# A change to a kernel

A Trainium2 kernel in raw Bass. Each change is traced through the code before it is run; then its result is given, and at the end why.

## The inputs

From the reference program:

~~~python
D_MODEL = 1024
BATCH = 1
SEQ = 2048
DEPTH = 1
MEM_LEN = 256
SB_HEADS = 4
SB_HEAD_DIM = 128
SB_WIDTH = SB_HEADS * SB_HEAD_DIM
Q_BLOCK = 128
POOL_WINDOWS = (2, 4, 8, 16)
POOL_GROUPS = 4
POOL_GROUP_DIM = 128
POOL_WIDTH = POOL_GROUPS * POOL_GROUP_DIM
LRU_BLOCKS = 8
LRU_BLOCK_DIM = 64
LRU_WIDTH = LRU_BLOCKS * LRU_BLOCK_DIM
CONV_WIDTH = 4
LRU_C = 8.0
XA_HEADS = 4
XA_HEAD_DIM = 128
XA_WIDTH = XA_HEADS * XA_HEAD_DIM
N_BRANCH = 4
BRANCH_WIDTH = 512
DN_ALPHA = (2 * DEPTH) ** 0.25
DN_BETA = (8 * DEPTH) ** -0.25
LN_EPS = 1e-5
SPLIT_SIZES = (SB_WIDTH, SB_WIDTH, SB_WIDTH, SB_WIDTH, POOL_WIDTH, POOL_WIDTH, LRU_WIDTH, LRU_WIDTH, XA_WIDTH, XA_WIDTH, N_BRANCH * D_MODEL)
IN_WIDTH = 10 * 512 + N_BRANCH * D_MODEL
kernel_name = 'hybrid_stickbreak_pool_rglru_memxattn'
_drawn_inputs = setup_inputs
def setup_inputs(seed: int = 0) -> dict:
    key = jax.random.key(seed)
    ks = jax.random.split(key, 20)
    f32 = jnp.float32
    nrm = lambda k, shape, fan_in, mult=1.0: jax.random.normal(k, shape, f32) * (fan_in ** -0.5) * mult
    x = jax.random.normal(ks[0], (BATCH, SEQ, D_MODEL), f32)
    mem = jax.random.normal(ks[1], (BATCH, MEM_LEN, D_MODEL), f32)
    w_in = nrm(ks[2], (DEPTH, D_MODEL, IN_WIDTH), D_MODEL)
    w_pool = nrm(ks[3], (DEPTH, POOL_GROUPS, POOL_GROUP_DIM, POOL_GROUP_DIM), POOL_GROUP_DIM)
    pool_scale = 1.0 + 0.02 * jax.random.normal(ks[4], (DEPTH, POOL_WIDTH), f32)
    conv_w = nrm(ks[5], (DEPTH, CONV_WIDTH, LRU_WIDTH), CONV_WIDTH)
    conv_b = 0.01 * jax.random.normal(ks[6], (DEPTH, LRU_WIDTH), f32)
    w_rg = nrm(ks[7], (DEPTH, LRU_BLOCKS, LRU_BLOCK_DIM, LRU_BLOCK_DIM), LRU_BLOCK_DIM)
    b_rg = 0.01 * jax.random.normal(ks[8], (DEPTH, LRU_WIDTH), f32)
    w_ig = nrm(ks[9], (DEPTH, LRU_BLOCKS, LRU_BLOCK_DIM, LRU_BLOCK_DIM), LRU_BLOCK_DIM)
    b_ig = 0.01 * jax.random.normal(ks[10], (DEPTH, LRU_WIDTH), f32)
    a_c = jax.random.uniform(ks[11], (DEPTH, LRU_WIDTH), f32, minval=0.9, maxval=0.999)
    sig = a_c ** (1.0 / LRU_C)
    lru_L = jnp.log(sig) - jnp.log1p(-sig)
    w_mem_kv = nrm(ks[12], (DEPTH, D_MODEL, 2 * XA_WIDTH), D_MODEL)
    w_branch = nrm(ks[13], (DEPTH, N_BRANCH, BRANCH_WIDTH, D_MODEL), BRANCH_WIDTH, DN_BETA)
    w_out = nrm(ks[14], (DEPTH, D_MODEL, D_MODEL), D_MODEL, DN_BETA)
    ln_g = 1.0 + 0.02 * jax.random.normal(ks[15], (DEPTH, D_MODEL), f32)
    ln_b = 0.02 * jax.random.normal(ks[16], (DEPTH, D_MODEL), f32)
    return {'x': x, 'mem': mem, 'w_in': w_in, 'w_pool': w_pool, 'pool_scale': pool_scale,
            'conv_w': conv_w, 'conv_b': conv_b, 'w_rg': w_rg, 'b_rg': b_rg, 'w_ig': w_ig, 'b_ig': b_ig,
            'lru_L': lru_L, 'w_mem_kv': w_mem_kv, 'w_branch': w_branch, 'w_out': w_out,
            'ln_g': ln_g, 'ln_b': ln_b}
def setup_inputs(seed=0):
    import zlib
    import numpy as np
    out = dict(_drawn_inputs(seed))
    spreads = {}
    factors = {'mem': 6.048,
     'pool_scale': 200.0,
     'conv_b': 200.0,
     'b_rg': 200.0,
     'b_ig': 200.0,
     'w_mem_kv': 5.701,
     'ln_g': 23.431,
     'ln_b': 23.421,
     'conv_w': 25.984,
     'w_rg': 64.0,
     'w_ig': 37.592,
     'lru_L': 44.536}
    for name, (base, spread) in spreads.items():
        noise = np.random.default_rng([zlib.crc32(name.encode()), seed]).standard_normal(out[name].shape)
        drawn = base * np.exp(spread * noise) if base else spread * noise
        out[name] = __import__('jax').numpy.asarray(drawn.astype(out[name].dtype))
    for name, factor in factors.items():
        out[name] = (out[name] * factor).astype(out[name].dtype)
    return out
~~~

## The kernel

This version passes the check below. Parts that the changes do not touch are left out, as marked.

~~~python
from contextlib import ExitStack
import concourse.bass as bass
from concourse import mybir
F32 = mybir.dt.float32
F32R = mybir.dt.float32r
ALU = mybir.AluOpType
ACT = mybir.ActivationFunctionType
AX_X = mybir.AxisListType.X
P = 128
SEQ = 2048
D = 1024
MEM = 256
HALVES = 2
T = SEQ // HALVES
C = 512
NC = T // C
KD = D // P
HEADS = 4
KB = HEADS
NB = 4
FT = D // P
TB = T // P
# ... lines 23 to 26 left out
TAPS = 4
# ... lines 28 to 31 left out
ROOT_DOWN = 2.0 ** -50
# ... lines 33 to 37 left out
P_TAPS, P_CB, P_BR, P_BI, P_NSP, P_SCALE = 0, 4, 5, 6, 7, 8
P_ALL = 9
POOL_OUT = [(g + 1) % 2 for g in range(4)]
def wait_if(engine, semaphore, count):
    if not (isinstance(count, int) and count <= 0):
        engine.wait_ge(semaphore, count)
def each(engine, first_too, n, body):
    if first_too:
        body(0)
    with engine.Fori(1 if first_too else 0, n) as i:
        body(i)
# ... lines 49 to 57 left out
def build(nc, xt, xrow, memt, w8, w4, wgate, wpool, prm, cst, ln_g, ln_b, out):
    with ExitStack() as ctx:
        base = (nc.sbuf_base + 31) // 32 * 32
        def at(name, offset, shape, dt=F32):
            return nc.alloc_sbuf_tensor_at(name, [P] + shape, dt, offset=base + offset)
        def sem(name):
            return ctx.enter_context(nc.semaphore(name))
        KIB = 1024
        XH = at("XH", 0, [KD, T], F32R)
        XL = at("XL", 32 * KIB, [KD, T], F32R)
        YH = at("YH", 64 * KIB, [KB, T], F32R)
        YL = at("YL", 80 * KIB, [KB, T], F32R)
        RAW = [at(f"RAW{i}", (96 + 4 * i) * KIB, [KD, P]) for i in range(2)]
        WH = [at(f"WH{i}", (104 + 4 * i) * KIB, [KD, P], F32R) for i in range(2)]
        WL = [at(f"WL{i}", (112 + 4 * i) * KIB, [KD, P], F32R) for i in range(2)]
# ... lines 73 to 79 stand in the diff
        DIAG = at("DIAG", RC + 1536, [P])
        COUNT = at("COUNT", RC + 2048, [len(WINDOWS), HALO])
        PRM = at("PRM", RC + 2304, [KB, P_ALL])
        GP = at("GP", RC + 2464, [P_ALL])
        HSTATE = at("HSTATE", RC + 2528, [KB])
        LHALO = at("LHALO", RC + 2560, [KB, 4])
        PHALO = at("PHALO", RC + 2624, [KB, HALO])
        SM = at("SM", RC + 2880, [32])
        SM2 = at("SM2", RC + 3008, [64])
# ... lines 89 to 106 left out
        V = at("V", R2 + 24 * KIB, [SEQ // P, P])
        SG = at("SG", R2 + 32 * KIB, [T])
        GT = [at(f"GT{i}", R2 + (32 + 4 * i) * KIB, [T]) for i in range(2)]
        PU = at("PU", R2, [HALO + T])
        PS = [at(f"PS{i}", R2 + (i + 1) * (HALO + T) * 4, [HALO + T]) for i in range(2)]
        p0 = R2 + 3 * (HALO + T) * 4
        PLH = at("PLH", p0, [T], F32R)
        PLL = at("PLL", p0 + 4 * KIB, [T], F32R)
        PG = at("PG", p0 + 8 * KIB, [T])
# ... lines 116 to 134 stand in the diff
        VM = at("VM", R2 + 14 * KIB, [MEM // P, P])
        AG = at("AG", R2 + 8 * KIB, [T])
        PR = [at(f"PR{c}", R2 + (16 + 4 * c) * KIB, [C // P, MEM]) for c in range(NC)]
        PT = [at(f"PT{c}", R2 + (24 + 4 * c) * KIB, [MEM // P, C]) for c in range(NC)]
        MH = [at(f"MH{i}", (16 + 4 * i) * KIB, [KD, P], F32R) for i in range(2)]
        ML = [at(f"ML{i}", (24 + 4 * i) * KIB, [KD, P], F32R) for i in range(2)]
        LNG = at("LNG", 48 * KIB, [D])
        LNB = at("LNB", 52 * KIB, [D])
# ... lines 143 to 151 left out
        PJ = [[bank(f"PJ{p}{c}") for c in range(NC)] for p in range(2)]
        Z = [bank(f"Z{i}") for i in range(2)]
        ACC = bank("ACC")
        OB = bank("OB")
        BR = [[Z[0], Z[1]], [ACC, OB]]
        ZB = [Z[0], Z[1], PJ[1][0], PJ[1][1]]
        ROWS = PJ[0] + Z + PJ[1] + [ACC, OB]
        w_raw = [sem(f"w_raw{i}") for i in range(2)]
        w_hi, w_lo = sem("w_hi"), sem("w_lo")
        tile_done = sem("tile_done")
        pj_free = sem("pj_free")
        b_raw = [sem(f"b_raw{i}") for i in range(2)]
        b_hi, b_lo, branch_done = sem("b_hi"), sem("b_lo"), sem("branch_done")
        c_in, c_made = sem("c_in"), sem("c_made")
        m_in, m_hi, m_lo = sem("m_in"), sem("m_hi"), sem("m_lo")
        mk_hi, mk_kept = sem("mk_hi"), sem("mk_kept")
        x_in, x_hi, x_lo = [sem(f"x_in{i}") for i in range(XP)], sem("x_hi"), sem("x_lo")
        q_hi, k_hi, v_t, v_tr, v_blk = sem("q_hi"), sem("k_hi"), sem("v_t"), sem("v_tr"), sem("v_blk")
        sb_sig = sem("sb_sig")
        kv_back, kv_kept = sem("kv_back"), sem("kv_kept")
        z_done, e_step, p_done, p_masked = sem("z_done"), sem("e_step"), sem("p_done"), sem("p_masked")
        m_done, p_hi, p_lo = sem("m_done"), sem("p_hi"), sem("p_lo")
        acc_done, arg_done, w_done, w_masked = sem("acc_done"), sem("arg_done"), sem("w_done"), sem("w_masked")
        pv_done = sem("pv_done")
        y_f, y_hi, y_lo = sem("y_f"), sem("y_hi"), sem("y_lo")
        gate_sig, gated, merged = sem("gate_sig"), sem("gated"), sem("merged")
        pw_in, pw_hi, pw_lo = sem("pw_in"), sem("pw_hi"), sem("pw_lo")
# ... lines 179 to 185 stand in the diff
        tr_done, pt_done, xo_done = sem("tr_done"), sem("pt_done"), sem("xo_done")
        part_done, part_free = sem("part_done"), sem("part_free")
        mt_hi, mt_lo = sem("mt_hi"), sem("mt_lo")
        xr_in = [sem(f"xr_in{i}") for i in range(TB)]
        ln_in, std_done = sem("ln_in"), sem("std_done")
        o_ready, o_out = sem("o_ready"), sem("o_out")
        small, xc_f, l_var, xm_step, var_done, zeroed, stat_done = (sem("small"), sem("xc_f"), sem("l_var"), sem("xm_step"),
                                                         sem("var_done"), sem("zeroed"), sem("stat_done"))
# ... lines 194 to 196 left out
        def first_tile(half, phase=0):
            return MEM_TILES + half * PER_HALF + phase
        M0, POOL0, M1, LRU0, M2, XA0, M3, WO0 = 16, 24, 32, 40, 48, 56, 64, 72
        PIECES = [(0, 6), (6, KD)]
        SPLITS = 2 * TB + 1
        Y_HALF = NB * KB * NC
        block = ctx.enter_context(nc.Block())
        @block.sync
        def _(sp):
# ... lines 206 to 213 left out
            sp.dma_start(PRM[:], prm).then_inc(c_in, 16)
# ... lines 215 to 224 left out
            for half in range(HALVES):
# ... lines 226 to 231 left out
                for n in range(NB):
                    at0 = (M0, M1, M2, M3)[n]
                    def pair_of_tiles(i, half=half):
                        for p in range(2):
                            load_w8(half, at0 + 2 * i + p, p)
                            f = 2 * i + p
                            wait_if(sp, b_lo, (half * NB + n) * FT + f - 1)
# ... lines 239 to 247 left out
                sp.wait_ge(y_lo, (half + 1) * Y_HALF)
                sp.wait_ge(branch_done, (half + 1) * NB * FT)
# ... lines 250 to 252 left out
                sp.wait_ge(tile_done, first_tile(half, WO0))
# ... lines 254 to 257 left out
                if half + 1 < HALVES:
                    for k in range(2):
                        load_w8(half + 1, k, k)
                    sp.wait_ge(part_done, TB * (half + 1))
                    for j in range(XP):
                        load_x(half + 1, j)
                for t in range(TB):
                    g = half * TB + t
                    sp.wait_ge(o_ready, g + 1)
                    sp.dma_start(out[g * P:(g + 1) * P, :], RES[t][:]).then_inc(o_out, 16)
# ... lines 268 to 274 stand in the diff
                    pe.wait_ge(pj_free, tile - 1)
# ... lines 276 to 281 stand in the diff
                                                  start=(k == 0 and n == 0), stop=(k == KD - 1 and n == 2))
                mm.then_inc(tile_done, 1)
            pe.wait_ge(c_made, 5)
            pe.wait_ge(m_lo, 1)
            for h in range(HEADS):
                p = h % 2
                pe.wait_ge(w_lo, h + 1)
                if h >= 2:
                    pe.wait_ge(pj_free, h - 1)
# ... lines 291 to 294 left out
                mm.then_inc(tile_done, 1)
            for h in range(HEADS):
                p = h % 2
                pe.wait_ge(w_lo, HEADS + h + 1)
                pe.wait_ge(pj_free, HEADS + h - 1)
# ... lines 300 to 305 left out
                mm.then_inc(tile_done, 1)
            def scores(half, h, s):
                s0 = half * HEADS * NS[0] + h * NS[half]
                c, b, a, first, end, diag = STEPS[half][s]
                if s == 0:
                    pe.wait_ge(pj_free, first_tile(half) + 4 * h + 2)
# ... lines 312 to 315 left out
                if s == EARLY:
                    pe.wait_ge(pj_free, first_tile(half) + 4 * h + 4)
# ... lines 318 to 324 left out
            def attention(half, h):
# ... lines 326 to 328 left out
                pe.wait_ge(pj_free, first_tile(half) + 4 * h + 4)
                wait_if(pe, arg_done, s0)
                wait_if(pe, y_f, half * Y_HALF + h * NC)
# ... lines 332 to 336 left out
                for s in range(EARLY, ns + USE):
# ... lines 338 to 352 left out
                    if r >= 0:
# ... lines 354 to 358 left out
                        if first:
                            wait_if(pe, y_f, half * Y_HALF + h * NC + c)
                        nc.tensor.matmul(OB[:, a:C], V[:, b, :], W[r % 2][:, a:C], start=first, stop=end,
                                         skip_group_check=True).then_inc(pv_done, 1)
                    r = s - SUMS
                    if 0 <= r < ns:
                        c, b, a, first, end, diag = steps[r]
                        if not end:
                            pe.wait_ge(arg_done, s0 + r + 1)
                            nc.tensor.matmul(ACC[:, a:C], CARRY[:], PHI[r % 4][:, a:C], start=False, stop=False,
# ... lines 369 to 395 stand in the diff
                    product(0, pair, x_parts=XP * half)
                    product(1, pair)
                    product(0, pair + 1)
                    for s in range(EARLY):
                        scores(half, h, s)
                    product(1, pair + 1)
                    attention(half, h)
                each(pe, half == 0, HEADS, head)
                merge(half, 0)
                for g in range(HEADS):
# ... lines 406 to 410 left out
                    pe.wait_ge(y_f, half * Y_HALF + (KB + g) * NC)
                    for n, (w, u) in enumerate(((WPH, PLH), (WPH, PLL), (WPL, PLH))):
                        for c in range(NC):
                            mm = nc.tensor.matmul(Z[c][:], w[:, g, :], u[:, c * C:(c + 1) * C], start=n == 0,
                                                  stop=n == 2)
                    mm.then_inc(mix_done, 1)
                merge(half, 1)
                def tile(g, half=half):
                    pair = first_tile(half, LRU0) // 2 + g
                    product(0, pair)
# ... lines 421 to 427 stand in the diff
                                mm = nc.tensor.matmul(BR[r][c][:], w[:, r, :], u[:, c * C:(c + 1) * C],
                                                      start=n == 0, stop=n == 2)
                        mm.then_inc(gates_done, 1)
                each(pe, half == 0, HEADS, tile)
                merge(half, 2)
                def turned_use(hh):
                    pe.wait_ge(pt_done, 2 * NC * hh)
# ... lines 435 to 440 left out
                def head(h, half=half):
# ... lines 442 to 447 left out
                    pe.wait_ge(pj_free, 2 * pair + 1)
                    for c in range(NC):
                        if c:
                            pe.wait_ge(y_f, half * Y_HALF + (3 * KB + h) * NC)
# ... lines 452 to 471 left out
                for part in range(2):
                    pe.wait_ge(w_lo, tile0 + 4 * (part + 1))
                    wo_h, wo_l = WO[part]
                    for t in range(TB):
                        split = half * SPLITS + part * TB + t + 2
                        if part:
                            pe.wait_ge(part_free, half * TB + t + 1)
                        else:
                            pe.wait_ge(pj_free, tile0 if t >= 4 else tile0 - 1)
# ... lines 481 to 490 left out
        def _(act):
# ... lines 492 to 538 left out
            def merge(half, n):
                tile0 = first_tile(half, (M0, M1, M2, M3)[n])
                g0 = (half * NB + n) * FT
                def pair(i, last):
                    for p in range(2):
                        f = 2 * i + p
                        if last and n == NB - 1 and p:
                            act.wait_ge(xo_done, (half + 1) * HEADS * NC)
                            act.wait_ge(y_lo, (half + 1) * Y_HALF)
                            for j in range(4):
                                split_out(half, j)
                        act.wait_ge(tile_done, tile0 + f + 1)
                        wait_if(act, merged, g0 + f - 1)
                        for c in range(NC):
                            nc.scalar.activation(GT[p][:, c * C:(c + 1) * C], PJ[p][c][:],
                                                 ACT.Sigmoid).then_inc(gate_sig, 1)
                        if not (last and n == NB - 1):
                            split_w(tile0 // 2 + i + 1, p)
                        if not last:
                            split_b(g0 // 2 + i + 1, p)
                table(SET_SIGMOID)
                split_b(g0 // 2, 0)
                split_b(g0 // 2, 1)
                if n == 0:
                    act.wait_ge(y_lo, half * Y_HALF + KB * NC)
                def pair_of_tiles(i, half=half):
                    pair(i, False)
                each(act, half == 0 and n == 0, FT // 2 - 1, pair_of_tiles)
                pair(FT // 2 - 1, True)
# ... lines 568 to 602 left out
            for half in range(HALVES):
# ... lines 604 to 606 left out
                def head(h, half=half):
# ... lines 608 to 613 left out
                    if half:
# ... lines 615 to 618 left out
                        act.dma_start(V[:, 0:TB, :].rearrange("p b d -> p (b d)"),
                                      v_keep[bass.ds(h, 1)].rearrange("o p n -> (o p) n")).then_inc(kv_back, 16)
                    act.wait_ge(tile_done, 2 * pair + 1)
                    for c in range(NC):
                        nc.scalar.mul(QH[:, c * C:(c + 1) * C], PJ[0][c][:], SCALE).then_inc(q_hi, 1)
                    split_w(pair + 1, 0)
                    act.wait_ge(tile_done, 2 * pair + 2)
                    for c in range(NC):
                        nc.scalar.copy(KH[:, half * T + c * C:half * T + (c + 1) * C], PJ[1][c][:]).then_inc(k_hi, 1)
                    split_w(pair + 1, 1)
                    table(SET_SIGMOID)
                    act.wait_ge(tile_done, 2 * pair + 3)
                    wait_if(act, y_lo, half * Y_HALF + NC * h)
                    for c in range(NC):
                        nc.scalar.activation(SG[:, c * C:(c + 1) * C], PJ[0][c][:], ACT.Sigmoid).then_inc(sb_sig, 1)
# ... lines 634 to 644 left out
                nc.scalar.copy(WPH[:], WPR[:]).then_inc(pw_hi, 1)
                for g in range(HEADS):
                    gg = half * HEADS + g
                    pair = first_tile(half, POOL0) // 2 + g
                    split_w(pair + 1, 0)
                    act.wait_ge(pl_f, gg + 1)
                    wait_if(act, mix_done, gg)
                    nc.scalar.copy(PLH[:], PS[POOL_OUT[g]][:, HALO:]).then_inc(pl_hi, 1)
                    act.wait_ge(tile_done, 2 * pair + 2)
                    act.wait_ge(y_lo, half * Y_HALF + (KB + g) * NC)
                    for c in range(NC):
# ... lines 656 to 680 stand in the diff
                    act.wait_ge(l_act, 9 * gg + 4)
                    nc.scalar.activation(LA[:], LR[:], ACT.Exp, scale=GP[:, P_NSP:P_NSP + 1]).then_inc(l_act, 1)
                    nc.scalar.activation(LT[:], LR[:], ACT.Tanh, scale=GP[:, P_NSP:P_NSP + 1]).then_inc(l_act, 1)
# ... lines 684 to 690 stand in the diff
                    pair = first_tile(half, XA0) // 2 + h
                    act.wait_ge(y_lo, half * Y_HALF + 3 * KB * NC)
                    wait_if(act, sc_done, 2 * NC * hh)
                    for i in range(2):
                        act.dma_start(KM[i][:].bitcast(F32), km_keep[bass.ds(h, 1), i].rearrange("o p n -> (o p) n")
                                      ).then_inc(km_back, 16)
                    act.wait_ge(tile_done, 2 * pair + 1)
                    for c in range(NC):
                        nc.scalar.mul(QH[:, c * C:(c + 1) * C], PJ[0][c][:], SCALE).then_inc(xq_hi, 1)
                    split_w(pair + 1, 0)
                    wait_if(act, xo_done, NC * hh)
                    act.dma_start(VM[:].rearrange("p m d -> p (m d)"),
                                  vm_keep[bass.ds(h, 1)].rearrange("o p n -> (o p) n")).then_inc(vm_back, 16)
# ... lines 704 to 713 left out
                    act.wait_ge(tile_done, 2 * pair + 2)
                    act.wait_ge(y_lo, half * Y_HALF + (3 * KB + h) * NC)
                    for c in range(NC):
                        nc.scalar.activation(AG[:, c * C:(c + 1) * C], PJ[1][c][:], ACT.Sigmoid).then_inc(x_sig, 1)
                    split_w(pair + 1, 1)
                each(act, half == 0, HEADS, head)
                merge(half, 3)
                tile0 = first_tile(half, WO0)
                act.wait_ge(tile_done, tile0)
                table(SET_SQRT)
                for s in range(2 * TB):
                    part, t = s // TB, s % TB
                    if s == 0:
                        for k, end in PIECES:
# ... lines 728 to 734 stand in the diff
                        split_out(half, 3 + s)
                    if half + 1 < HALVES and s == TB + 3:
                        for p in range(2):
                            act.wait_ge(w_raw[p], 8 * first_tile(half + 1) + 16)
                            nc.scalar.copy(WH[p][:], RAW[p][:]).then_inc(w_hi, 1)
                    if s > TB:
                        g = half * TB + t - 1
                        act.wait_ge(var_done, g + 1)
                        nc.scalar.activation(SM2[:, 16:17], SM2[:, 13:14], ACT.Sqrt).then_inc(std_done, 1)
                act.wait_ge(var_done, (half + 1) * TB)
                nc.scalar.activation(SM2[:, 16:17], SM2[:, 13:14], ACT.Sqrt).then_inc(std_done, 1)
        @block.vector
        def _(dve):
            chain = [0]
            def link(ins):
                chain[0] += 1
                ins.then_inc(small, 1)
                dve.wait_ge(small, chain[0])
            V_ = nc.vector
            def copy(dst, src):
                return V_.tensor_scalar(dst, src, 1.0, None, ALU.mult)
# ... lines 756 to 777 left out
            def rest_x(half, j):
                k = slice(j * KD // XP, (j + 1) * KD // XP)
                dve.wait_ge(x_hi, XP * half + j + 1)
                V_.tensor_tensor(XL[:, k, :], XRAW[:, k, :], XH[:, k, :].bitcast(F32), ALU.subtract).then_inc(x_lo, 1)
            dve.wait_ge(m_hi, 2)
            V_.tensor_tensor(MTL[:], MRAW[:], MTH[:].bitcast(F32), ALU.subtract).then_inc(m_lo, 1)
# ... lines 784 to 791 left out
            def merge(half, n):
                tile0 = first_tile(half, (M0, M1, M2, M3)[n])
                g0 = (half * NB + n) * FT
                def product(f, p):
                    dve.wait_ge(branch_done, g0 + f + 1)
                    dve.wait_ge(gate_sig, 2 * (g0 + f + 1))
                    for c in range(NC):
                        s = slice(c * C, (c + 1) * C)
                        mm = V_.tensor_tensor(GT[p][:, s], BR[p][c][:], GT[p][:, s], ALU.mult)
                    mm.then_inc(pj_free, 1)
                last = n == NB - 1
                with dve.Fori(0, FT // 2 - last) as i:
                    for p in range(2):
                        product(2 * i + p, p)
                if last:
                    product(FT - 2, 0)
                    for k in range(4):
                        rest_out(half, k)
                    product(FT - 1, 1)
# ... lines 811 to 816 left out
            def keep_y(half, n, h, c, src):
                dve.wait_ge(y_f, half * Y_HALF + (n * KB + h) * NC + c + 1)
                s = slice(c * C, (c + 1) * C)
                dst = YH[:, h, s] if isinstance(h, int) else YH[:, bass.ds(h, 1), s].rearrange("p o n -> p (o n)")
                copy(dst, src).then_inc(y_hi, 1)
# ... lines 822 to 863 left out
            for half in range(HALVES):
# ... lines 865 to 869 left out
                def head(h, half=half):
# ... lines 871 to 889 left out
                    mm.then_inc(pj_free, 1)
                    for s in range(EARLY):
                        softplus(half, h, s)
                    dve.wait_ge(tile_done, 2 * pair + 4)
# ... lines 894 to 896 left out
                    mm.then_inc(pj_free, 1)
# ... lines 898 to 900 left out
                for g in range(HEADS):
                    gg = half * HEADS + g
# ... lines 903 to 907 left out
                    dve.wait_ge(tile_done, 2 * pair + 1)
                    for c in range(NC):
                        mm = V_.tensor_copy(PU[:, HALO + c * C:HALO + (c + 1) * C], PJ[0][c][:])
                    mm.then_inc(pj_free, 1)
                    dve.wait_ge(pj_free, 2 * pair + 1)
                    if half == 0:
                        link(V_.tensor_copy(PHALO[:, g, :], PU[:, T:]))
                    wait_if(dve, pl_lo, gg)
# ... lines 916 to 927 left out
                    V_.scalar_tensor_tensor(dst[:, a:], cur[:, a:], 1.0 / WINDOWS[g], PU[:, a:], ALU.mult,
                                            ALU.subtract).then_inc(pl_f, 1)
                    for c in range(NC):
                        dve.wait_ge(p_sig, NC * gg + c + 1)
                        q = PG[:, c * C:(c + 1) * C]
                        mm = V_.tensor_tensor(q, PJ[1][c][:], q, ALU.mult)
                    mm.then_inc(pj_free, 1)
                    dve.wait_ge(mix_done, gg + 1)
                    dve.wait_ge(pj_free, 2 * pair + 2)
                    for c in range(NC):
                        q = PG[:, c * C:(c + 1) * C]
                        V_.scalar_tensor_tensor(q, Z[c][:], PRM[:, g, P_SCALE:P_SCALE + 1], q, ALU.mult, ALU.mult
# ... lines 940 to 996 stand in the diff
                    hh = half * HEADS + h
                    dve.wait_ge(pj_free, first_tile(half, XA0) + 2 * h + 2)
                    for c in range(NC):
                        dve.wait_ge(xo_done, NC * hh + c + 1)
                        q = AG[:, c * C:(c + 1) * C]
                        V_.tensor_tensor(q, BR[1][c][:], q, ALU.mult).then_inc(y_f, 1)
                    for c in range(NC):
                        keep_y(half, 3, h, c, AG[:, c * C:(c + 1) * C])
                def head(h, half=half):
# ... lines 1006 to 1012 left out
                    mm.then_inc(pj_free, 1)
# ... lines 1014 to 1016 left out
                    for c in range(NC):
                        m = 16 * c
                        for i in range(2):
                            dve.wait_ge(sc_done, 2 * (NC * hh + c) + i + 1)
                            V_.reduce_max(SM[:, m + 2 * i:m + 2 * i + 2],
                                          BR[c][i][:].rearrange("p (t m) -> p t m", t=2), AX_X).then_inc(xm_step, 1)
                        dve.wait_ge(xm_step, NX * hh + 2 * c + 2)
                        V_.tensor_scalar(SM[:, m + 4:m + 8], SM[:, m:m + 4], -1.0, None, ALU.mult).then_inc(mx_done, 1)
                    for c in range(NC):
# ... lines 1026 to 1029 left out
                        for t in range(C // P):
                            V_.tensor_scalar(PR[c][:, t, :], PR[c][:, t, :], SM[:, m + 12 + t:m + 13 + t], None,
                                             ALU.mult).then_inc(nm_done, 1)
# ... lines 1033 to 1036 left out
                    mm.then_inc(pj_free, 1)
                    for c in range(NC):
                        for m in range(MEM // P):
                            dve.wait_ge(tr_done, 2 * (NC * hh + c) + m + 1)
                            V_.tensor_copy(PT[c][:, m, :], BR[c][m][:]).then_inc(pt_done, 1)
# ... lines 1042 to 1078 left out
        def _(pool):
            G_ = nc.gpsimd
            def rest_w(pair, p):
                pool.wait_ge(w_hi, 2 * pair + p + 1)
                G_.tensor_tensor(WL[p][:], RAW[p][:], WH[p][:].bitcast(F32), ALU.subtract).then_inc(w_lo, 1)
# ... lines 1084 to 1086 left out
            def rest_y(half, n, h, c, src):
                pool.wait_ge(y_hi, half * Y_HALF + (n * KB + h) * NC + c + 1)
                s = slice(c * C, (c + 1) * C)
                if isinstance(h, int):
                    hi, lo = YH[:, h, s], YL[:, h, s]
                else:
                    hi, lo = (y[:, bass.ds(h, 1), s].rearrange("p o n -> p (o n)") for y in (YH, YL))
                G_.tensor_tensor(lo, src, hi.bitcast(F32), ALU.subtract).then_inc(y_lo, 1)
# ... lines 1095 to 1102 left out
            def merge(half, n):
                tile0 = first_tile(half, (M0, M1, M2, M3)[n])
                g0 = (half * NB + n) * FT
                def pair(i, last):
                    for p in range(2):
                        f = 2 * i + p
                        if not (last and n == NB - 1):
                            rest_w(tile0 // 2 + i + 1, p)
                        if not last:
                            rest_b(g0 // 2 + i + 1, p)
                        if last and n == NB - 1 and p:
                            rest_merged(half, 0, 0)
                        pool.wait_ge(pj_free, tile0 + f + 1)
                        wait_if(pool, merged, g0 + f)
                        d = MERGED[:, f, :] if isinstance(f, int) else \
                            MERGED[:, bass.ds(f, 1), :].rearrange("p o n -> p (o n)")
                        G_.tensor_tensor(d, d, GT[p][:], ALU.add).then_inc(merged, 1)
                rest_b(g0 // 2, 0)
                rest_b(g0 // 2, 1)
                if n == 0:
                    pool.wait_ge(pv_done, HEADS * (NS[0] + half * NS[1]))
                    G_.memset(MERGED[:], 0.0).then_inc(zeroed, 1)
                    pool.wait_ge(zeroed, half + 1)
                def pair_of_tiles(i, half=half):
                    pair(i, False)
                each(pool, half == 0 and n == 0, FT // 2 - 1, pair_of_tiles)
                pair(FT // 2 - 1, True)
            def rest_p(half, h, s):
# ... lines 1131 to 1133 left out
                G_.tensor_tensor(PLO[s % 4][:, a:C], PF[s % 2][:, a:C], PHI[s % 4][:, a:C].bitcast(F32),
                                 ALU.subtract).then_inc(p_lo, 1)
            def attention(half, h):
                steps, ns = STEPS[half], NS[half]
                s0 = half * HEADS * NS[0] + h * ns
                for s in range(EARLY, ns + USE):
                    r = s - SUMS
                    if 0 <= r < ns and steps[r][5]:
# ... lines 1142 to 1144 left out
                        G_.tensor_tensor(m, m, DIAG[:], ALU.mult).then_inc(w_masked, 1)
# ... lines 1146 to 1153 left out
            for half in range(HALVES):
# ... lines 1155 to 1165 left out
                G_.tensor_tensor(WPL[:], WPR[:], WPH[:].bitcast(F32), ALU.subtract).then_inc(pw_lo, 1)
                for g in range(HEADS):
                    gg = half * HEADS + g
                    pair = first_tile(half, POOL0) // 2 + g
                    rest_w(pair + 1, 0)
                    pool.wait_ge(pl_hi, gg + 1)
                    G_.tensor_tensor(PLL[:], PS[POOL_OUT[g]][:, HALO:], PLH[:].bitcast(F32), ALU.subtract
                                     ).then_inc(pl_lo, 1)
                    rest_w(pair + 1, 1)
# ... lines 1175 to 1190 stand in the diff
                        rest_y(half, 3, h, c, AG[:, c * C:(c + 1) * C])
                def head(h, half=half):
                    pair = first_tile(half, XA0) // 2 + h
                    rest_w(pair + 1, 0)
                    if not (isinstance(h, int) and h == 0):
                        x_output(h - 1)
                    rest_w(pair + 1, 1)
                head(0)
# ... lines 1199 to 1210 left out
def kernel(**inputs):
# ... lines 1212 to 1228 left out
    wgate = np.zeros((KB, P, 2, P), np.float32)
# ... lines 1230 to 1254 left out
~~~

## The check

Each version is built for the chip and then run in the instruction-level simulator with its race detector on. The run must end, and the outputs must be finite and agree with the reference within bounds. A version can fail by a data race, a semaphore race, a deadlock, NaN or inf, wrong values, a read of memory that it has not written, or a refusal by the build. The simulator fills memory that was never written with NaN and refuses most reads of bytes that still belong to an earlier tile.

## Change 1, to the kernel above

~~~diff
--- before.py
+++ after.py
@@ -73,7 +73,7 @@
         BRAW = [at(f"BRAW{i}", (120 + 2 * i) * KIB, [KB, P]) for i in range(2)]
         BH = [at(f"BH{i}", (124 + 2 * i) * KIB, [KB, P], F32R) for i in range(2)]
         BL = [at(f"BL{i}", (128 + 2 * i) * KIB, [KB, P], F32R) for i in range(2)]
-        R1, R2, RC = 132 * KIB, 164 * KIB, 204 * KIB
+        R1, R2, RC = 132 * KIB, 164 * KIB, 204 * KIB + 64
         IDENT = at("IDENT", RC, [P])
         SUFFIX = at("SUFFIX", RC + 512, [P], F32R)
         CARRY = at("CARRY", RC + 1024, [P], F32R)
@@ -116,19 +116,14 @@
         WPR = at("WPR", p0 + 12 * KIB, [HEADS, P])
         WPH = at("WPH", p0 + 14 * KIB, [HEADS, P], F32R)
         WPL = at("WPL", p0 + 16 * KIB, [HEADS, P], F32R)
-        LU = at("LU", R2, [4 + T])
-        l0 = R2 + (T + 8) * 4
-        XC = at("XC", l0, [T])
-        XCH = at("XCH", l0 + 4 * KIB, [T], F32R)
-        XCL = at("XCL", l0 + 8 * KIB, [T], F32R)
-        LT = at("LT", l0 + 4 * KIB, [T])
-        LI = at("LI", l0 + 12 * KIB, [T])
-        LR = at("LR", l0 + 16 * KIB, [T])
-        LA = at("LA", l0 + 20 * KIB, [T])
-        LG = at("LG", R2 + (T + 8) * 4 + 8 * KIB, [T])
-        WGR = at("WGR", l0 + 24 * KIB, [2, P])
-        WGH = at("WGH", l0 + 25 * KIB, [2, P], F32R)
-        WGL = at("WGL", l0 + 26 * KIB, [2, P], F32R)
+        XC = [at(f"XC{i}", R2 + 4 * i * KIB, [T]) for i in range(2)]
+        LI, LR, LA, LT, LG = (at(n, R2 + 4 * (i + 2) * KIB, [T]) for i, n in enumerate(("LI", "LR", "LA", "LT", "LG")))
+        LU = at("LU", R2 + 28 * KIB, [4 + T])
+        XCH = at("XCH", R2 + 32 * KIB + 32, [T], F32R)
+        XCL = at("XCL", R2 + 36 * KIB + 32, [T], F32R)
+        WGH = at("WGH", 124 * KIB, [2, P], F32R)
+        WGR = at("WGR", 125 * KIB, [2, P])
+        WGL = at("WGL", 128 * KIB, [2, P], F32R)
         KMA = [at(f"KMA{i}", (64 + 4 * i) * KIB, [HEADS, MEM], F32R) for i in range(2)]
         VMA = at("VMA", 72 * KIB, [HEADS, MEM // P, P])
         KM = [at(f"KM{i}", R2 + (12 + i) * KIB, [MEM], F32R) for i in range(2)]
@@ -179,7 +174,7 @@
         pu_step, pl_f, pl_hi, pl_lo = sem("pu_step"), sem("pl_f"), sem("pl_hi"), sem("pl_lo")
         p_sig, p_silu, mix_done = sem("p_sig"), sem("p_silu"), sem("mix_done")
         gw_in, gw_hi, gw_lo = sem("gw_in"), sem("gw_hi"), sem("gw_lo")
-        lu_step, xc_hi, xc_lo, gates_done, l_act, l_dve = (sem("lu_step"), sem("xc_hi"), sem("xc_lo"),
+        xc_hi, xc_lo, gates_done, l_act, l_dve = (sem("xc_hi"), sem("xc_lo"),
                                                            sem("gates_done"), sem("l_act"), sem("l_dve"))
         km_back, vm_back, xq_hi, x_sig, x_silu = sem("km_back"), sem("vm_back"), sem("xq_hi"), sem("x_sig"), sem("x_silu")
         sc_done, mx_done, ex_done, nm_done = sem("sc_done"), sem("mx_done"), sem("ex_done"), sem("nm_done")
@@ -268,7 +263,7 @@
             sp.wait_ge(o_out, 16 * HALVES * TB)
         @block.tensor
         def _(pe):
-            def product(p, pair, x_parts=None):
+            def product(p, pair, x_parts=None, inside=None):
                 tile = 2 * pair + p
                 pe.wait_ge(w_lo, tile + 1)
                 if not (isinstance(pair, int) and pair == 0):
@@ -276,6 +271,8 @@
                 for k in range(KD):
                     if x_parts is not None and k % (KD // XP) == 0:
                         pe.wait_ge(x_lo, x_parts + k // (KD // XP) + 1)
+                    if inside and k == KD // 2:
+                        inside()
                     for n, (w, x) in enumerate(((WH, XH), (WH, XL), (WL, XH))):
                         for c in range(NC):
                             mm = nc.tensor.matmul(PJ[p][c][:], w[p][:, k, :], x[:, k, c * C:(c + 1) * C],
@@ -369,27 +366,26 @@
                                              skip_group_check=True)
                             nc.tensor.matmul(ACC[:, a:C], CARRY[:], PLO[r % 4][:, a:C], start=False, stop=True,
                                              skip_group_check=True)
-            def merge_pair(half, n, i, behind=None):
-                pair = (first_tile(half, (M0, M1, M2, M3)[n])) // 2 + i
-                b0 = (half * NB + n) * FT
-                for p in range(2):
-                    product(p, pair)
-                    if behind and p == 0:
-                        behind()
-                    pe.wait_ge(b_lo, b0 + 2 * i + p + 1)
-                    if p == 0:
-                        pe.wait_ge(y_lo, half * Y_HALF + (n + 1) * KB * NC)
-                    for k in range(KB):
-                        for m, (w, y) in enumerate(((BH, YH), (BH, YL), (BL, YH))):
-                            for c in range(NC):
-                                mm = nc.tensor.matmul(BR[p][c][:], w[p][:, k, :], y[:, k, c * C:(c + 1) * C],
-                                                      start=(k == 0 and m == 0), stop=(k == KB - 1 and m == 2))
-                    mm.then_inc(branch_done, 1)
-            def merge(half, n, behind=None):
-                if behind:
-                    merge_pair(half, n, 0, behind)
-                with pe.Fori(1 if behind else 0, FT // 2) as i:
-                    merge_pair(half, n, i)
+            def branch(half, n, i, p):
+                pe.wait_ge(b_lo, (half * NB + n) * FT + 2 * i + p + 1)
+                if p == 0:
+                    pe.wait_ge(y_lo, half * Y_HALF + (n + 1) * KB * NC)
+                for k in range(KB):
+                    for m, (w, y) in enumerate(((BH, YH), (BH, YL), (BL, YH))):
+                        for c in range(NC):
+                            mm = nc.tensor.matmul(BR[p][c][:], w[p][:, k, :], y[:, k, c * C:(c + 1) * C],
+                                                  start=(k == 0 and m == 0), stop=(k == KB - 1 and m == 2))
+                mm.then_inc(branch_done, 1)
+            def merge(half, n, inside=None):
+                pair = first_tile(half, (M0, M1, M2, M3)[n]) // 2
+                product(0, pair, inside=inside)
+                product(1, pair)
+                branch(half, n, 0, 0)
+                branch(half, n, 0, 1)
+                with pe.Fori(1, FT // 2) as i:
+                    for p in range(2):
+                        product(p, pair + i)
+                        branch(half, n, i, p)
             for half in range(HALVES):
                 def head(h, half=half):
                     pair = first_tile(half) // 2 + 2 * h
@@ -421,7 +417,10 @@
                     product(1, pair)
                     pe.wait_ge(xc_lo, half * HEADS + g + 1)
                     pe.wait_ge(gw_lo, half * HEADS + g + 1)
-                    wait_if(pe, l_act, 9 * (half * HEADS + g))
+                    if isinstance(g, int):
+                        wait_if(pe, l_act, 9 * half * HEADS)
+                    else:
+                        pe.wait_ge(l_act, 9 * (half * HEADS + g) - 5)
                     for r in range(2):
                         for n, (w, u) in enumerate(((WGH, XCH), (WGH, XCL), (WGL, XCH))):
                             for c in range(NC):
@@ -656,25 +655,27 @@
                         nc.scalar.activation(PG[:, c * C:(c + 1) * C], PJ[1][c][:], ACT.Sigmoid).then_inc(p_sig, 1)
                     split_w(pair + 1, 1)
                 merge(half, 1)
-                def tile(g, half=half):
+                for g in range(HEADS):
                     gg = half * HEADS + g
                     pair = first_tile(half, LRU0) // 2 + g
+                    act.wait_ge(branch_done, (half * NB + 2) * FT)
                     wait_if(act, gates_done, 2 * gg)
                     wait_if(act, gw_lo, gg)
-                    act.dma_start(WGR[:].rearrange("p r n -> p (r n)"),
-                                  wgate[bass.ds(g, 1)].rearrange("o p n -> (o p) n")).then_inc(gw_in, 16)
+                    act.dma_start(WGR[:].rearrange("p r n -> p (r n)"), wgate[g]).then_inc(gw_in, 16)
                     split_w(pair + 1, 0)
                     act.wait_ge(gw_in, 16 * gg + 16)
                     nc.scalar.copy(WGH[:], WGR[:]).then_inc(gw_hi, 1)
                     act.wait_ge(xc_f, gg + 1)
-                    nc.scalar.copy(XCH[:], XC[:]).then_inc(xc_hi, 1)
+                    nc.scalar.copy(XCH[:], XC[g % 2][:]).then_inc(xc_hi, 1)
                     split_w(pair + 1, 1)
                     table(SET_SIGMOID)
+                    act.wait_ge(y_f, half * Y_HALF + (2 * KB + g) * NC)
                     for r, dst in enumerate((LR, LI)):
                         act.wait_ge(gates_done, 2 * gg + r + 1)
                         for c in range(NC):
                             nc.scalar.activation(dst[:, c * C:(c + 1) * C], BR[r][c][:], ACT.Sigmoid,
                                                  bias=GP[:, P_BR + r:P_BR + r + 1]).then_inc(l_act, 1)
+                    act.wait_ge(y_lo, half * Y_HALF + (2 * KB + g) * NC)
                     for c in range(NC):
                         nc.scalar.activation(LG[:, c * C:(c + 1) * C], PJ[1][c][:], ACT.Sigmoid).then_inc(l_act, 1)
                     table(SET_EXP_TANH)
@@ -684,7 +685,6 @@
                     table(SET_SQRT)
                     act.wait_ge(l_var, gg + 1)
                     nc.scalar.activation(LR[:], LR[:], ACT.Sqrt, scale=-ROOT_UP).then_inc(l_act, 1)
-                each(act, half == 0, HEADS, tile)
                 merge(half, 2)
                 def head(h, half=half):
                     hh = half * HEADS + h
@@ -728,7 +728,7 @@
                             act.wait_ge(merged, (half * NB + NB - 1) * FT + end)
                             nc.scalar.copy(MH[0][:, k:end, :], MERGED[:, k:end, 0:P]).then_inc(mt_hi, 1)
                     else:
-                        act.wait_ge(part_done, half * TB + min(max(s - 1, 0), TB))
+                        wait_if(act, part_done, half * TB + min(s - 1, TB))
                         act.wait_ge(tile_done, tile0 + max(s - 1 - TB, 0))
                         nc.scalar.copy(MH[t % 2][:], MERGED[:, :, t * P:(t + 1) * P]).then_inc(mt_hi, 1)
                     if 1 <= s <= 4:
@@ -940,57 +940,53 @@
                                                 ).then_inc(y_f, 1)
                         keep_y(half, 1, g, c, q)
                 merge(half, 1)
-                NL = 12
-                def tile(g, half=half):
+                dve.wait_ge(merged, (half * NB + 2) * FT)
+                for g in range(HEADS + 1):
                     gg = half * HEADS + g
                     pair = first_tile(half, LRU0) // 2 + g
-                    count = [0]
-                    def step(ins):
-                        count[0] += 1
-                        ins.then_inc(lu_step, 1)
-                        dve.wait_ge(lu_step, NL * gg + count[0])
-                    def col(x):
-                        return x[:, bass.ds(g, 1)]
-                    wait_if(dve, l_act, 9 * gg)
-                    step(copy(GP[:], col(PRM).rearrange("p o n -> p (o n)")))
-                    step(copy(LU[:, 0:4], col(LHALO).rearrange("p o n -> p (o n)")))
-                    dve.wait_ge(tile_done, 2 * pair + 1)
-                    for c in range(NC):
-                        mm = V_.tensor_copy(LU[:, 4 + c * C:4 + (c + 1) * C], PJ[0][c][:])
-                    mm.then_inc(pj_free, 1)
-                    dve.wait_ge(pj_free, 2 * pair + 1)
-                    step(copy(col(LHALO).rearrange("p o n -> p (o n)"), LU[:, T:T + 4]))
-                    step(V_.tensor_scalar(XC[:], LU[:, 1:1 + T], GP[:, 0:1], GP[:, P_CB:P_CB + 1], ALU.mult, ALU.add))
-                    for j in range(1, TAPS):
-                        mm = V_.scalar_tensor_tensor(XC[:], LU[:, 1 + j:1 + j + T], GP[:, j:j + 1], XC[:],
-                                                     ALU.mult, ALU.add)
-                        if j < TAPS - 1:
-                            step(mm)
-                    mm.then_inc(xc_f, 1)
-                    dve.wait_ge(xc_hi, gg + 1)
-                    dve.wait_ge(y_lo, half * Y_HALF + (2 * KB + g) * NC)
-                    V_.tensor_tensor(XCL[:], XC[:], XCH[:].bitcast(F32), ALU.subtract).then_inc(xc_lo, 1)
-                    for c in range(NC):
-                        dve.wait_ge(l_act, 9 * gg + 5 + c)
-                        q = LG[:, c * C:(c + 1) * C]
-                        mm = V_.tensor_tensor(q, PJ[1][c][:], q, ALU.mult)
-                    mm.then_inc(pj_free, 1)
-                    dve.wait_ge(l_act, 9 * gg + 8)
-                    step(V_.tensor_tensor(LR[:], LA[:], LA[:], ALU.mult))
-                    V_.scalar_tensor_tensor(LR[:], LR[:], 1.0, LT[:], ALU.add, ALU.mult).then_inc(l_var, 1)
-                    dve.wait_ge(l_act, 9 * gg + 9)
-                    step(V_.scalar_tensor_tensor(LR[:], LR[:], ROOT_DOWN, LI[:], ALU.mult, ALU.mult))
-                    step(V_.tensor_tensor(LR[:], LR[:], XC[:], ALU.mult))
-                    step(copy(SM2[:, 0:1], col(HSTATE)))
-                    step(V_.tensor_tensor_scan(LT[:], LA[:], LR[:], SM2[:, 0:1], ALU.mult, ALU.add))
-                    step(copy(col(HSTATE), LT[:, T - 1:T]))
-                    assert count[0] == NL
-                    dve.wait_ge(pj_free, 2 * pair + 2)
-                    for c in range(NC):
-                        s = slice(c * C, (c + 1) * C)
-                        V_.tensor_tensor(LG[:, s], LT[:, s], LG[:, s], ALU.mult).then_inc(y_f, 1)
-                        keep_y(half, 2, g, c, LG[:, s])
-                each(dve, half == 0, HEADS, tile)
+                    if g < HEADS:
+                        xc = XC[g % 2]
+                        link(V_.tensor_copy(GP[:], PRM[:, g, :]))
+                        link(V_.tensor_copy(LU[:, 0:4], LHALO[:, g, :]))
+                        dve.wait_ge(tile_done, 2 * pair + 1)
+                        for c in range(NC):
+                            mm = V_.tensor_copy(LU[:, 4 + c * C:4 + (c + 1) * C], PJ[0][c][:])
+                        mm.then_inc(pj_free, 1)
+                        dve.wait_ge(pj_free, 2 * pair + 1)
+                        link(V_.tensor_copy(LHALO[:, g, :], LU[:, T:T + 4]))
+                        link(V_.tensor_scalar(xc[:], LU[:, 1:1 + T], GP[:, 0:1], GP[:, P_CB:P_CB + 1], ALU.mult,
+                                              ALU.add))
+                        for j in range(1, TAPS):
+                            mm = V_.scalar_tensor_tensor(xc[:], LU[:, 1 + j:1 + j + T], GP[:, j:j + 1], xc[:],
+                                                         ALU.mult, ALU.add)
+                            if j < TAPS - 1:
+                                link(mm)
+                        mm.then_inc(xc_f, 1)
+                    if g:
+                        dve.wait_ge(l_act, 9 * gg)
+                        link(V_.scalar_tensor_tensor(LR[:], LR[:], ROOT_DOWN, LI[:], ALU.mult, ALU.mult))
+                    if g < HEADS:
+                        dve.wait_ge(xc_hi, gg + 1)
+                        V_.tensor_tensor(XCL[:], xc[:], XCH[:].bitcast(F32), ALU.subtract).then_inc(xc_lo, 1)
+                    if g:
+                        link(V_.tensor_tensor(LR[:], LR[:], XC[(g - 1) % 2][:], ALU.mult))
+                        link(V_.tensor_copy(SM2[:, 0:1], HSTATE[:, g - 1:g]))
+                        link(V_.tensor_tensor_scan(LT[:], LA[:], LR[:], SM2[:, 0:1], ALU.mult, ALU.add))
+                        link(V_.tensor_copy(HSTATE[:, g - 1:g], LT[:, T - 1:T]))
+                        dve.wait_ge(pj_free, 2 * pair)
+                        for c in range(NC):
+                            s = slice(c * C, (c + 1) * C)
+                            V_.tensor_tensor(LG[:, s], LT[:, s], LG[:, s], ALU.mult).then_inc(y_f, 1)
+                            keep_y(half, 2, g - 1, c, LG[:, s])
+                    if g < HEADS:
+                        for c in range(NC):
+                            dve.wait_ge(l_act, 9 * gg + 5 + c)
+                            q = LG[:, c * C:(c + 1) * C]
+                            mm = V_.tensor_tensor(q, PJ[1][c][:], q, ALU.mult)
+                        mm.then_inc(pj_free, 1)
+                        dve.wait_ge(l_act, 9 * gg + 8)
+                        link(V_.tensor_tensor(LR[:], LA[:], LA[:], ALU.mult))
+                        V_.scalar_tensor_tensor(LR[:], LR[:], 1.0, LT[:], ALU.add, ALU.mult).then_inc(l_var, 1)
                 merge(half, 2)
                 NX = 6
                 def x_output(h, half=half):
@@ -1175,16 +1171,18 @@
                     for c in range(NC):
                         rest_y(half, 1, g, c, PG[:, c * C:(c + 1) * C])
                 merge(half, 1)
-                def tile(g, half=half):
+                for g in range(HEADS + 1):
                     gg = half * HEADS + g
                     pair = first_tile(half, LRU0) // 2 + g
-                    rest_w(pair + 1, 0)
-                    pool.wait_ge(gw_hi, gg + 1)
-                    G_.tensor_tensor(WGL[:], WGR[:], WGH[:].bitcast(F32), ALU.subtract).then_inc(gw_lo, 1)
-                    rest_w(pair + 1, 1)
-                    for c in range(NC):
-                        rest_y(half, 2, g, c, LG[:, c * C:(c + 1) * C])
-                each(pool, half == 0, HEADS, tile)
+                    if g < HEADS:
+                        rest_w(pair + 1, 0)
+                        pool.wait_ge(gw_hi, gg + 1)
+                        G_.tensor_tensor(WGL[:], WGR[:], WGH[:].bitcast(F32), ALU.subtract).then_inc(gw_lo, 1)
+                    if g:
+                        for c in range(NC):
+                            rest_y(half, 2, g - 1, c, LG[:, c * C:(c + 1) * C])
+                    if g < HEADS:
+                        rest_w(pair + 1, 1)
                 merge(half, 2)
                 def x_output(h, half=half):
                     for c in range(NC):
~~~

### Trace

1. Hunks in order.
   - RC moves up 64 bytes. The LRU buffers are re-laid: XC doubled, LI/LR/LA/LT/LG at R2+8..28 KiB, LU at R2+28 KiB, XCH/XCL at R2+32/36 KiB+32, WGH/WGR/WGL at 124/125/128 KiB.
   - `lu_step` goes.
   - PE `product` gains `inside` at k == 4.
   - PE `merge` now issues product 0, product 1, branch 0, branch 1 for the first pair, then a loop from 1.
   - PE gates wait on `l_act` becomes 9·gg−5.
   - ACT LRU tile is unrolled, with new waits on `branch_done`, `y_f` and `y_lo`.
   - ACT's WO `part_done` wait goes through `wait_if`.
   - DVE LRU becomes a 5-trip loop that finishes tile g−1 inside trip g, using `link`.
   - Pool LRU becomes 5 trips, with `rest_y` of g−1 between the two `rest_w`.

2. Layout. LU is 1028·4 = 4112 B, so it ends at R2+32 KiB+16, below XCH at +32. XCL ends at R2+40 KiB+32 = 204 KiB+32, below RC = 204 KiB+64. The last printed RC buffer, SM2, ends at RC+3264 = 212224 B relative to `base`. The Trainium skill gives about 208 KiB usable, so about 600 B remain. Buffers in the left-out lines cannot be added. Starts are multiples of 32.

3. Does LU/XCH/XCL clobber GT (R2+32..40 KiB) while merge 1 uses it? DVE first executes `dve.wait_ge(merged, (half * NB + 2) * FT)`: 16 in half 0, 48 in half 1, exactly the Pool adds through merge 1. ACT writes XCH only after `xc_f`, behind that wait. In the other direction, ACT's sigmoid into GT in merge 2 follows its wait for `gates_done` 2·gg+2 of tile 3. The gate matmuls had read XCH and XCL, and the last LU read precedes `xc_f`. Ordered both ways.

4. WGH/WGR occupy BH[0] (124..126 KiB) and WGL occupies the first half of BL[0]. ACT waits `branch_done` ≥ 16 in half 0 before the DMA into WGR. PE's branch waits `b_lo`, so Pool's reads of BH are behind it too. Pool writes WGL after `gw_hi`, also behind it. The last pair of merge 1 skips `split_b` (`if not last`), so no prefetched B data is destroyed. Merge 2's `split_b(g0 // 2, 0)` comes after `gates_done`, and PE waited `gw_lo` first, so WGR and WGL readers are finished. `wgate[g]` has the same [P, n] view the old `ds` rearrangement produced.

5. The other R2 overlaps at LRU entry: XC, LI, LR and the rest lie on PU, PS, PLH, PLL, PG, WPR, WPH, WPL. DVE's `merged` wait and ACT's `branch_done` wait both follow PE's `y_lo` wait in merge 1, hence every pooling output. At exit, XA's ACT waits `y_lo` ≥ half·32+24 before loading KM or writing QH. That needs Pool's last `rest_y`, after DVE's final reads. No stale reader remains.

6. GP in trip g is rewritten without the removed `wait_if(dve, l_act, 9 * gg)`. Is ACT still using the previous GP? ACT's l_act order is four sigmoids, two LG sigmoids, Exp, Tanh, Sqrt. GP appears only in the four biases and the Exp/Tanh scales, counts 1..8; Sqrt has an immediate scale. Trip g−1 ended with `dve.wait_ge(l_act, 9 * gg + 8)` for its own gg. For g=1, half 0, that is 8: GP is free.

7. XC parity. Trip 2 writes XC[0]. Its readers are ACT's XCH copy of tile 0 (`xc_hi` 1 waited in trip 0), DVE's XCL subtract, and `LR * XC[0]` in trip 1, linked. Trip 4 (g=HEADS) reads XC[1], tile 3. Indices agree, and each tap is linked except the last, whose `xc_f` returns through `xc_hi`.

8. LR, LI, LA, LT across tiles. ACT's tile g waits `y_f` ≥ half·32+(8+g)·2 before the sigmoids into LR/LI. For g=1 this is 18, tile 0's second output, issued after the linked scan and HSTATE copy. Thus LA and LT are free for Exp and Tanh as well. LG is rewritten only after `y_lo` reaches the same number, Pool's read of tile g−1. DVE's LG multiplication waits `l_act` 9·gg+5+c.

9. Recurrence counts. Trip 1 waits `l_act` 9 (tile 0's Sqrt), which waits `l_var` 1 from trip 0. `dve.wait_ge(pj_free, 2 * pair)` in trip g is tile g−1's 2·(pair−1)+2, covering the unlinked LG product. In trip 4 it is first+48, the last LRU tile. HSTATE uses column g−1. The `small` chain counts in Python, which suits the now unrolled tile.

10. PE gates. Are the BR banks free with 9·gg−5? For gg=1 the wait is 4, exactly the four sigmoids reading BR of tile 0. For half 1, g=0, it is 31 = 27+4. Merge 1's readers of BR are closed separately: product 1 of the first LRU tile waits `pj_free` first+40, all eight merge products. XCH is rewritten only after ACT waits `gates_done` 2·gg; XCL only after `xc_hi`, behind that.

11. Could the five-trip pipeline cycle? Trip g of DVE needs `l_act` 9·gg, from ACT's tile g−1, and `xc_hi` gg+1, which ACT issues before its new `y_f` wait. DVE then produces `y_f`, ACT continues, and Pool's `rest_y(g-1)` needs only `y_hi`. Pool's `rest_w(pair+1,1)` comes after it and is needed by PE's product 1 of tile g+1, not by tile g. Product 0 of g+1 needs `w_lo` from `rest_w(pair+1,0)`, issued earlier. PJ1 is freed at trip g's end, after LG's sigmoid, which needs `y_lo` of g−1. Trip 4 needs nothing from a fifth tile. No cycle in printed lines.

12. PE merge order. Product 1 in merge 0 now precedes the `y_lo` wait, and PJ[1] doubles as ZB. Could scores still be under read? PE has already issued the PV matmul of every step, which consumes W computed from those scores; its exact wait is in left-out lines. Within the attention heads, the next head's `product(1, pair)` likewise follows attention, and W's dependence orders the readers. Weights for the first pair come from the phase before, not from merge's own branch, so no new cycle arises. BR writes still follow `y_lo` in branch 0; later trips have product p before branch p, with `pj_free` covering f−2.

13. `inside` puts the last XA head's work at k == 4 of a PJ[0] group. By the PSUM page of the Trainium skill, `first_mm` clears only its own bank × quadrants; BR banks differ from PJ[0], so the partial sum survives. Its printed wait (`pt_done`) comes from DVE, which prints no dependence on merge 3's first tile. The call itself is left out, so whether it passes the third argument by position is not visible.

14. WO. In the `else`, s ≥ 1, so min(s−1,TB) equals the old expression; a zero count is merely skipped. ACT's `split_out` protection is unchanged.

15. New operands: `tensor_copy` between fp32 SBUF views on DVE, and Pool's subtract on SBUF only. LHALO and HSTATE keep their handles; their initialisation is in unchanged lines.

16. Weighing: no fault found. The riskiest new access is XCH/XCL/LU over GT, closed by `dve.wait_ge(merged, (half * NB + 2) * FT)` on entry and ACT's `gates_done` wait on exit. Residual doubt lies in left-out helpers, the `merge(half, 3, ...)` call and the 64-byte shift. The forecast is a pass.

Verdict before the run: it passes the check (chance of passing: 85 in 100).

### Result

The version passed the check.

## Why change 1 passed

A near version failed with a data race:

~~~text
RaceCondition: Single-core race (core 0)
WRITE(LU_127) without proper synchronization with prior op READ(GT0_109) which is Pool instruction #187, but this WRITE is only synchronized with Pool instructions through #186.
Prior Instruction I-13727 :  PL TensorTensor wait:S[merged]>=14 out=[dt.float32@MERGED_78_set+6144:[[8192, 128], [1, 1024]]] in=[dt.float32@MERGED_78_set+6144:[[8192, 128], [1, 1024]], dt.float32@GT0_109_set:[[1024, 128], [1, 1024]]] op=AluOpType.add  update:S[merged]++1
Current Instruction I-11334 : DVE TensorCopy out=[dt.float32@LU_127_set+516:[[1028, 128], [1, 512]]] in=[dt.float32@PJ01_set:[[512, 128], [1, 512]]]  update:S[pj_free]++1
~~~

From that version to this one:

~~~diff
--- before.py
+++ after.py
@@ -941,4 +941,5 @@
                         keep_y(half, 1, g, c, q)
                 merge(half, 1)
+                dve.wait_ge(merged, (half * NB + 2) * FT)
                 for g in range(HEADS + 1):
                     gg = half * HEADS + g
~~~

The change moves `LU` to `R2 + 28 * KIB`. Its 1028 fp32 values take 4112 B, so its last 16 bytes lie on the start of `GT[0]` at `R2 + 32 * KIB`. `XCH` and `XCL` also lie over GT. The old `LU` began at `R2` and ended far below GT.

Pool still reads GT in merge 1's adds when DVE leaves that merge. DVE's own waits there are on `branch_done` and `gate_sig`. ACT issues the last sigmoid after `wait_if(act, merged, g0 + f - 1)`, which is 14 for f = 7 in half 0. That covers Pool's adds through f = 5, not f = 6 and f = 7.

The one differing line, `dve.wait_ge(merged, (half * NB + 2) * FT)`, asks for 16 in half 0, which covers both. Without it the message reports exactly this pair: the add with `merged]>=14` and MERGED offset 6144 (f = 6) reads GT0. The second `LU` copy, elements 516 to 1027, reaches GT0's first 16 bytes. DVE is synchronised only through #186, while the read is #187.

The rule comes from the code's addresses and the message: a write over shared bytes needs a wait that covers the other engine's last read. The same line orders ACT's `XCH` write through `xc_f`; the near version lacks that order too, but its message reports only the `LU` write.

The trace in hindsight. The forecast was right. Step 3 decided it: it found the LU/XCH/XCL overlap with GT and named the wait, with counts 16 and 48, both recounted as correct. Recounted and holding: SM2's end at 212224, the gate waits 4 and 31, `y_f` 18, `pj_free` first+48.

Step 3 did not show why DVE's other waits fall short; the near run does. Steps 12 and 13 rest partly on left-out lines: the PV wait and the `merge(half, 3, ...)` call. Step 2's space doubt rests on left-out buffers. The pass settles these for the build and simulator: the 64-byte shift fits, and the unseen call and the reordered merge raise no fault there. It settles nothing about the chip.

To carry over. When a change re-lays a phase's buffers over one that another engine reads at the end of the previous phase, count whether the first writer's waits reach that engine's last read, and include the few bytes by which a padded buffer overruns its slot.
